# A change to a kernel

A Trainium2 kernel in raw Bass. Each change is traced through the code before it is run; then its result is given, and at the end why.

## The inputs

From the reference program:

~~~python
D_MODEL = 1024
BATCH = 1
SEQ = 2048
DEPTH = 1
DEC_BATCH = 8
DEC_SEQ = 4
PAST_LEN = 2048
PAGE_SIZE = 128
HEAD_DIM = 64
ATT_WIDTH = D_MODEL // 2
ATT_HEADS = ATT_WIDTH // HEAD_DIM
SSM_WIDTH = D_MODEL - ATT_WIDTH
SSM_CH = 16
SSM_GROUPS = SSM_WIDTH // SSM_CH
SSM_STATE = 64
DILATIONS = ((128, 1), (512, 4), (2048, 16))
MAX_SPAN = max(w for w, _ in DILATIONS)
Q_BLOCK = 128
FFN_HIDDEN = -(-8 * D_MODEL // (3 * 256)) * 256
N_MOD = 6
EPS = 1e-6
kernel_name = 'hymba_s5_longnet_decode_step'
~~~

The reference program's inputs, by name, type and shape:

~~~text
x_prompt: float32 [1, 2048, 1024]
x_sample: float32 [8, 4, 1024]
cache_k: float32 [1, 8, 2048, 8, 64]
cache_v: float32 [1, 8, 2048, 8, 64]
state_ssm_re: float32 [1, 8, 32, 64]
state_ssm_im: float32 [1, 8, 32, 64]
c_prompt: float32 [1, 1024]
c_sample: float32 [8, 1024]
norm1_g: float32 [1, 1024]
norm2_g: float32 [1, 1024]
w_ada: float32 [1, 1024, 6144]
b_ada: float32 [1, 6144]
w_in: float32 [1, 1024, 2048]
q_gain: float32 [1, 64]
k_gain: float32 [1, 64]
ssm_a_re: float32 [1, 32, 64]
ssm_a_im: float32 [1, 32, 64]
ssm_log_dt: float32 [1, 32]
ssm_b_re: float32 [1, 32, 64, 16]
ssm_b_im: float32 [1, 32, 64, 16]
ssm_c_re: float32 [1, 32, 16, 64]
ssm_c_im: float32 [1, 32, 16, 64]
ssm_d: float32 [1, 512]
w_glu: float32 [1, 512, 512]
attn_out_g: float32 [1, 512]
ssm_out_g: float32 [1, 512]
w_out: float32 [1, 1024, 1024]
w_gate: float32 [1, 1024, 2816]
w_up: float32 [1, 1024, 2816]
w_down: float32 [1, 2816, 1024]
~~~

## The kernel

This version passes the check below. Parts that the changes do not touch are left out, as marked.

~~~python
import concourse.bass as bass
from concourse import mybir
from contextlib import ExitStack
import math
F32 = mybir.dt.float32
F32R = mybir.dt.float32r
ALU = mybir.AluOpType
ACT = mybir.ActivationFunctionType
AX = mybir.AxisListType
D = 1024
SEQ = 2048
NB, TS = 8, 4
# ... lines 13 to 22 left out
KT = D // 128
# ... lines 24 to 64 left out
    def __init__(self, add, i=None, mult=0):
        self.add, self.i, self.mult = add, i, mult
# ... lines 67 to 85 left out
def lookahead(eng, ahead, behind, tiles, sections):
    ahead(Turn(0))
    def step(n):
        if n.i is not None or n.add + 1 < tiles:
            ahead(n + 1)
# ... lines 91 to 117 left out
def attention_parts(nc, t, const, P, M, sig, sample):
# ... lines 119 to 163 left out
    turn_index = {u: x for x, u in enumerate(turn_order)}
# ... lines 165 to 183 left out
    mask = [M.at(f"a_mask{i}", [128, 2 * QB], at) for i, at in enumerate((M.early + 43008, M.early + 44032, M.last + 28928))]
    with ExitStack() as banks:
        B = Pool_(nc, banks)
        s_ps = [[B.ps(f"a_s_ps{x}{y}", [128, 512]) for y in range(2)] for x in range(2)]
        t_ps = [B.ps(f"a_t_ps{x}", [128, 512]) for x in range(2)]
        o_ps = [B.ps(f"a_o_ps{x}", [128, 512]) for x in range(2)]
# ... lines 190 to 201 left out
    def turned_out(eng, move, u):
# ... lines 203 to 206 left out
        elif u[0] in ("q", "k"):
# ... lines 208 to 219 left out
    def pool_part(pool):
# ... lines 221 to 223 left out
        for i, (_, d) in enumerate(DILATIONS):
# ... lines 225 to 434 left out
def front_stage(nc, t, const, keep):
# ... lines 436 to 438 left out
    W2 = 2 * D
# ... lines 440 to 452 left out
    with ExitStack() as ctx:
        P = Pool_(nc, ctx, owner=keep["owner"])
        with ExitStack() as under:
            w_raw = [[under.enter_context(nc.sbuf_tensor(f"p_raw{a}{k}", [128, W2], F32)) for k in range(KT)] for a in range(2)]
            hT_raw = under.enter_context(nc.sbuf_tensor("p_hT_raw", [128, 2, 2, D], F32))
        w = [[P.sb(f"p_w{a}{k}", [128, W2], F32R) for k in range(KT)] for a in range(2)]
        homes["hT"] = nc.sbuf_base
        hT = P.sb("p_hT", [128, 2, 2, KT, 128], F32R)
        homes["A"] = nc.sbuf_base
        A = P.sb("p_scale", [128, D])
        B = P.sb("p_shift", [128, D])
# ... lines 464 to 476 left out
        ss = P.sb("p_ss", [128, 3])
# ... lines 478 to 481 left out
        homes["ab"] = nc.sbuf_base
        ab = P.sb("z_ab", [128, 2, 2, 16, 16])
        cin = P.sb("z_cin", [128, 4, ST])
        din = P.sb("z_din", [GROUPS, CH])
        dT = P.sb("z_dT", [CH, GROUPS])
        bA, bJ, b1, b2, bbA, bbJ, cA, cJ = (P.sb("z_" + v, [128, OCT, CH]) for v in ("bA", "bJ", "b1", "b2", "bbA", "bbJ", "cA", "cJ"))
        t1, t2, cm = (P.sb("z_" + v, [128, UG, LC + 1, CH]) for v in ("t1", "t2", "cm"))
        wA, wJ, cmJ = (P.sb("z_" + v, [128, UG, LC, CH]) for v in ("wA", "wJ", "cmJ"))
        wT = P.sb("z_wT", [128, 2, UG, 128])
        m_sb = P.sb("z_m", [CH, 2 * UG, 128])
        zeros = P.sb("z_zeros", [128, 128])
        first = P.sb("p_first", [128, 128])
        hT_ps = P.ps("p_hT_ps", [128, D])
        out_ps = P.ps("p_out_ps", [128, W2])
        psX = P.ps("p_psX", [128, 512])
        psY = P.ps("p_psY", [128, 512])
        M = const["memory"]
        u0 = M.at("y_u0", [128, HALF, LC, 128], homes["x"])
        ug = keep["ug"] = [M.at("y_ug0", [128, HALF, GB, LC, CH], homes["hT"] + 8192), None]
        uS = keep["uS"] = [M.at("y_uS0", [NB, GROUPS // 2, LC, CH], homes["A"]), None]
        zw0 = keep["zw0"] = M.at("y_zw0", [128, 2 * GB * 128], homes["ring"])
        t01 = keep["t01"] = M.at("y_t01", [128, 2, UG, NCH], homes["qk"])
        hin = keep["hin"] = M.at("y_hin", [128, 2, 4, ST], homes["ab"])
        keep["vu"] = vu
        for v in ("u0_loaded", "w0_loaded", "t01_loaded", "hin_loaded", "uS0_moved", "us_zeroed", "grouped"):
            keep[v] = P.sem("y_" + v)
        sm = vu[:, SUM].rearrange("p (j g) -> p j g", g=GROUPS)
        prm = vu[0:GROUPS, 768:1024].rearrange("p (j n) -> p j n", n=ST)
        cs = h[0:NC, :]
        g0 = hT_raw[:, 1, 0]
        tab = ring[:, 0].rearrange("p (a g k) -> p a g k", a=2, g=UG)
        tt = ring[:, 1, 0:UG * NCH].rearrange("p (g k) -> p g k", g=UG)
        ident, eps, sgn, nsgn = (const[v] for v in ("ident", "eps", "sgn", "nsgn"))
        pw, rho8, z = keep["pw"], keep["rho8"], t["zc"]
        (ARE, AIM, LDT, TRE, TH, K, R, SIN, SINH, COS, A1R, A1I, RHO, DEN, F1, F2, FR, FI, E8R, E8I, X1, X2, DT, NR) = range(24)
        d_ada = [P.sem(f"p_dada{k}") for k in range(KT)]
        d_win = [P.sem(f"p_dwin{k}") for k in range(KT)]
        d_pair = P.sem2("p_dpair")
        (d_c, d_prm, d_ba, d_mst, d_g, d_x, d_qk, d_v, d_u, d_sA, d_sg, d_zc, d_zw, d_zm) = (
            P.sem("p_" + v) for v in ("dc", "dprm", "dba", "dmst", "dg", "dx", "dqk", "dv", "du", "dsA", "dsg",
                                      "dzc", "dzw", "dzm"))
        d_ba0, d_gain, d_oct, d_zero, d_zt = (const["pool_" + v] for v in ("bias", "gain", "octet", "zero", "table"))
# ... lines 524 to 532 stand in the diff
        block = ctx.enter_context(nc.Block())
        w_ada_v = t["w_ada"]
        b_ada_v = t["b_ada"].rearrange("(o n) -> o n", o=1)
        def load_mod_bias(eng, r):
            for c in range(4):
                n = r * W2 + c * 512
                eng.dma_start(mod[32 * c:32 * c + NC, :], b_ada_v[:, n:n + 512].broadcast_to([NC, 512])).then_inc(d_ba if r else d_ba0, 16)
        def store_mod(eng, r):
            for c in range(4):
                n = r * W2 + c * 512
                eng.dma_start(t["mod"][:, n:n + 512], mod[32 * c:32 * c + NC, :]).then_inc(d_mst, 16)
        def load_octet(eng, o):
            gs = slice(o * OCT, (o + 1) * OCT)
            for dst, (top, bottom) in ((bA, ("ssm_b_re", "ssm_b_im")), (bJ, ("ssm_b_im", "ssm_b_re"))):
                for part, name in enumerate((top, bottom)):
                    eng.dma_start(dst[part * ST:(part + 1) * ST], t[name][gs].rearrange("g n c -> n g c")).then_inc(d_oct, 16)
            for j, name in enumerate(("ssm_c_re", "ssm_c_im", "ssm_c_im", "ssm_c_re")):
                eng.dma_start(cin[:, j, :], t[name][gs].rearrange("g c n -> (g c) n")).then_inc(d_oct, 16)
        @block.sync
        def _(sp):
            for k in range(KT):
                sp.dma_start(w_raw[1][k][:, :], w_ada_v[k * 128:(k + 1) * 128, 0:W2]).then_inc(d_ada[k], 16)
                if k == 1:
                    sp.dma_start(x[:, :], t["x_prompt"][at(0), :]).then_inc(d_x, 16)
                    sp.dma_start(g0, t["norm1_g"].rearrange("(o n) -> o n", o=1).broadcast_to([128, D])).then_inc(d_g, 16)
            for k in range(KT):
                sp.dma_start(w_raw[0][k][:, :], t["w_in"][k * 128:(k + 1) * 128, :]).then_inc(d_win[k], 16)
            def load_x(n):
                sp.wait_ge(partial, n)
                sp.dma_start(x[0:rows(n), :], t["x_sample"] if n == LAST else t["x_prompt"][at(n), :]).then_inc(d_x, 16)
            def load_pair(j):
                r, k = 1 + j // KT, j % KT
                if j:
                    sp.wait_ge(s_pair, j)
                for f in range(2):
                    sp.dma_start(ring[:, f, :], w_ada_v[k * 128:(k + 1) * 128, r * W2 + f * D:r * W2 + (f + 1) * D]).then_inc(d_pair[f], 16)
            def zc_block(u):
                return z[u // 4], (u % 4) * UG
            sp.wait_ge(added, 1)
            store_mod(sp, 0)
            load_x(1)
            load_pair(0)
            def load_u0(half, ks):
                first, end = (half * NCH // HALF + ks.start) * LC, (half * NCH // HALF + ks.stop) * LC
                if half == 0:
                    sp.wait_ge(hTp, T)
# ... lines 579 to 598 left out
            for n in range(LAST):
# ... lines 600 to 626 left out
                if n == LAST - 2:
                    load_modulation(sp, t, A[0:NS, :], 1, d_sA, True)
                    load_modulation(sp, t, B[0:NS, :], 0, d_sA, True)
                    sp.wait_ge(hTp, LAST)
# ... lines 631 to 645 left out
            sp.wait_ge(keep["us_zeroed"], 1)
            for s in range(TS):
                sp.dma_start(uS[0][:, :, TS + s, :], vu[s:NS:TS, AW:AW + SW // 2].rearrange("b (g c) -> b g c", c=CH)).then_inc(keep["uS0_moved"], 16)
            sp.wait_ge(qk_gained, T)
            sp.dma_start(t["q"][at(LAST), :], qk[0:NS, 0:AW]).then_inc(d_qk, 16)
            sp.dma_start(t["k_new"], qk[0:NS, AW:2 * AW]).then_inc(d_qk, 16)
            sp.wait_ge(d_zt, 16 * UNITS)
            sp.wait_ge(d_zw, 16 * UNITS)
            sp.dma_start(zw0[:, :], z[0][:, Z_W:Z_M]).then_inc(keep["w0_loaded"], 16)
            sp.wait_ge(d_mst, 64 * 3)
            sp.wait_ge(d_zc, 32 * UNITS)
            sp.wait_ge(d_zm, 16 * LC * UNITS // 2)
            sp.wait_ge(d_qk, 32 * T)
            sp.dma_start(t01[:, :, :, :], z[0][:, Z_T:Z_COLS].rearrange("p (a g k) -> p a g k", a=2, g=GB)[:, :, 0:UG, :]).then_inc(keep["t01_loaded"], 16)
            sp.wait_ge(v_out, T)
            sp.dma_start(t["v_new"], vu[0:NS, 0:AW]).then_inc(d_v, 16)
            keep["v_stored"] = (d_v, 16 * T)
        @block.scalar
        def _(act):
            act.dma_start(cs[0:1, :], t["c_prompt"]).then_inc(d_c, 16)
            act.dma_start(cs[1:NC, :], t["c_sample"]).then_inc(d_c, 16)
            for j, name in enumerate(("ssm_a_re", "ssm_a_im")):
                act.dma_start(prm[:, 2 * j:2 * j + 2, :], t[name].unsqueeze(1).broadcast_to([GROUPS, 2, ST])).then_inc(d_prm, 16)
            act.dma_start(sm[:, LDT, :], t["ssm_log_dt"].rearrange("(o n) -> o n", o=1).broadcast_to([128, GROUPS])).then_inc(d_prm, 16)
            act.wait_ge(d_c, 32)
            act.activation(cs, cs, ACT.Silu).then_inc(s_silu, 1)
            act.wait_ge(d_prm, 16 * 3)
            act.activation(sm[:, DT, :], sm[:, LDT, :], ACT.Exp).then_inc(s_dt, 1)
            act.wait_ge(s_th, 1)
            act.activation(sm[:, RHO, :], sm[:, TRE, :], ACT.Exp).then_inc(s_rho, 1)
            act.activation(rho8[:, :], sm[:, TRE, :], ACT.Exp, scale=float(LC)).then_inc(s_rho, 1)
            act.wait_ge(s_th, 2)
            act.activation(sm[:, SIN, :], sm[:, R, :], ACT.Sin).then_inc(s_sin, 1)
            act.activation(sm[:, SINH, :], sm[:, R, :], ACT.Sin, scale=0.5).then_inc(s_sin, 1)
            def norm(n):
                r = rows(n)
                act.wait_ge(d_x, 16 * (n + 1))
                if n == 0:
                    act.wait_ge(s_cTp, 1)
                else:
                    act.wait_ge(hTp, n)
                if n == LAST:
# ... lines 688 to 695 stand in the diff
                act.wait_ge(hTp, n + 1)
                if n >= 2:
                    act.wait_ge(um, n - 1)
                if n == 1:
                    act.wait_ge(scaled, 1)
                act.activation(hT[:, n % 2, 0, :, 0:r], hT_ps[:, :].rearrange("p (k n) -> p k n", n=128)[:, :, 0:r], ACT.Copy).then_inc(hT_hi, 1)
            def rounded(k):
                act.wait_ge(d_win[k], 16)
                act.wait_ge(s_mm, k + 1)
                act.activation(w[1][k][:, :], w_raw[0][k][:, :], ACT.Copy).then_inc(w_hi, 1)
            def turned_weights(u):
                act.wait_ge(s_wt, u + 1)
                act.wait_ge(d_zw, 16 * u)
                act.activation(wT[:, :, :, :].rearrange("p a g c -> p (a g c)"), psY[:, :], ACT.Copy).then_inc(s_wTo, 1)
            def out_v(n):
                r = rows(n)
                act.wait_ge(vm, n + 1)
                if n:
                    act.wait_ge(d_v, 16 * n)
                act.activation(vu[0:r, 0:AW], out_ps[0:r, D:D + AW], ACT.Copy).then_inc(v_out, 1)
            def out_u(n):
                r = rows(n)
                act.wait_ge(um, n + 1)
                if n:
                    act.wait_ge(d_u, 16 * n)
                act.activation(vu[0:r, AW:D], out_ps[0:r, D + AW:2 * D], ACT.Copy).then_inc(u_out, 1)
            norm(0)
            rounded(0)
            act.wait_ge(spread, 1)
            act.activation(B[:, :], out_ps[:, 0:D], ACT.Copy).then_inc(s_B, 1)
            for k in range(1, 3):
                rounded(k)
            turned(0)
            for k in range(3, KT):
                rounded(k)
            norm(1)
            for n in range(T):
                r = rows(n)
                if n + 1 == LAST:
                    norm(LAST)
                if n == LAST:
                    turned_weights(n - 1)
                act.wait_ge(qkm, n + 1)
                if n:
                    act.wait_ge(d_qk, 32 * n)
                act.activation(qk[0:r, :], out_ps[0:r, 0:2 * AW], ACT.Square).then_inc(qk_sq, 1)
                if n + 1 < T:
                    turned(n + 1)
                act.wait_ge(qk_ss, n + 1)
                act.activation(hss[0:r, 1, :], hss[0:r, 0, :], ACT.Sqrt, scale=1.0 / HD, bias=eps[0:r, :]).then_inc(qk_root, 1)
# ... lines 746 to 752 left out
                else:
# ... lines 754 to 759 left out
                    for j, name in enumerate(("state_ssm_re", "state_ssm_im", "state_ssm_im", "state_ssm_re")):
# ... lines 761 to 763 left out
        def _(pe):
# ... lines 765 to 793 left out
            for c in range(4):
                mm = pe.matmul(out_ps[:, c * 512:(c + 1) * 512], first[32 * c:32 * c + 32, :], mod[32 * c:32 * c + 32, :], start=True, stop=True)
            mm.then_inc(spread, 1)
# ... lines 797 to 806 left out
            def turn(n):
                r = rows(n)
                pe.wait_ge(normed, n + 1)
                if n:
                    pe.wait_ge(hT_lo, n)
                for k in range(KT):
                    mm = pe.transpose(hT_ps[:, k * 128:k * 128 + r], h[0:r, k * 128:(k + 1) * 128], ident[0:r, 0:r])
                mm.then_inc(hTp, 1)
            def product(n, c, k):
                out = out_ps[:, c * 512:(c + 1) * 512]
                for i, (a, b) in enumerate(((0, 1), (0, 0), (1, 1))):
                    mm = pe.matmul(out, hT[:, n % 2, a, k, :], w[b][k][:, c * 512:(c + 1) * 512],
                                   start=(k == 0 and i == 0), stop=(k == KT - 1 and i == 2))
                if k == KT - 1 and c:
                    mm.then_inc((None, qkm, vm, um)[c], 1)
            def turn_w(u):
                pe.wait_ge(s_w, 2 * u + 2)
                if u == 0:
                    pe.wait_ge(s_cT, 1)
                else:
                    pe.wait_ge(s_m, u)
                if u % 4 == 0 and u:
                    pe.wait_ge(s_small, u // 4 + 1)
                for a, v in enumerate((wA, wJ)):
                    for g in range(UG):
                        mm = pe.transpose(psY[:, (a * UG + g) * 128:(a * UG + g + 1) * 128], v[:, g].rearrange("p s c -> p (s c)"), ident[:, :])
                mm.then_inc(s_wt, 1)
            def toeplitz(u):
                pe.wait_ge(s_wTo, u + 1)
                pe.wait_ge(s_cm, 2 * u + 1)
                if u % 4 == 3 and u + 1 < UNITS:
                    turn_c(u // 4 + 1, psY[:, 256:512])
                for g in range(UG):
                    mm = pe.matmul(psY[0:CH, g * 128:(g + 1) * 128], bbA[:, UG * (u % 4) + g, :], cm[:, g, 0:LC, :].rearrange("p s c -> p (s c)"),
                                   start=True, stop=True)
                mm.then_inc(s_mp, 1)
            def between(n, i):
                if PAIRS0 <= n < PAIRS1:
                    pair((n - PAIRS0) * TILE_PAIRS + i)
                if i == 1 and n + 1 < T:
                    turn(n + 1)
                if i == (0 if n == LAST else 1):
# ... lines 849 to 858 stand in the diff
                    if cs_[0] == 2 and k == KT - 3:
                        turn(1)
            for n in range(1, T):
                pe.wait_ge(hT_lo, n + 1)
                for i, c in enumerate((0, 1, 3, 2) if n == LAST else range(4)):
                    pe.wait_ge((qk_normed, qk_normed, v_out, u_out)[c], n)
                    for k in range(KT):
                        product(n, c, k)
                    between(n, i)
        @block.vector
        def _(dve):
            st = Steps(dve, s_dve)
            s_ = lambda j: sm[:, j, :]
            mul = lambda o, a, b: dve.tensor_tensor(o, a, b, ALU.mult)
            add = lambda o, a, b: dve.tensor_tensor(o, a, b, ALU.add)
            sub = lambda o, a, b: dve.tensor_tensor(o, a, b, ALU.subtract)
            dve.memset(mod[:, :], 0.0).then_inc(cleared, 1)
            dve.memset(pw[:, 0, :, 0:1], 1.0)
            dve.memset(pw[:, 1, :, 0:1], 0.0)
            st.link(dve.memset(cT[:, :, :], 0.0))
            dve.wait_ge(s_cTp, 1)
            dve.tensor_copy(cT[:, :, 0:NC], psY[:, 0:KT * NC].rearrange("p (k n) -> p k n", n=NC)).then_inc(s_cT, 1)
            dve.wait_ge(s_prmT, 1)
            dve.tensor_copy(sm[:, ARE:AIM + 1, :], hT_ps[:, 0:2 * GROUPS].rearrange("p (a g) -> p a g", a=2)).then_inc(s_taken, 1)
            dve.wait_ge(s_taken, 1)
            dve.wait_ge(s_dt, 1)
            mul(s_(TRE), s_(DT), s_(ARE)).then_inc(s_th, 1)
            st.link(mul(s_(TH), s_(DT), s_(AIM)))
            st.link(dve.tensor_scalar(s_(X1), s_(TH), 1.0 / (2 * math.pi), ROUND, ALU.mult, ALU.add))
            st.link(dve.tensor_scalar(s_(K), s_(X1), -ROUND, None, ALU.add))
            st.link(dve.scalar_tensor_tensor(s_(X1), s_(K), -TWO_PI_HI, s_(TH), ALU.mult, ALU.add))
            st.link(dve.scalar_tensor_tensor(s_(X2), s_(K), -TWO_PI_LO, s_(X1), ALU.mult, ALU.add))
            dve.tensor_scalar(s_(R), s_(X2), 3.1415925, -3.1415925, ALU.min, ALU.max).then_inc(s_th, 1)
            mul(s_(F1), s_(ARE), s_(ARE))
            st.link(mul(s_(F2), s_(AIM), s_(AIM)))
            st.link(add(s_(DEN), s_(F1), s_(F2)))
            dve.wait_ge(s_sin, 2)
            dve.wait_ge(s_rho, 2)
            st.link(mul(s_(X1), s_(SINH), s_(SINH)))
            st.link(dve.tensor_scalar(s_(COS), s_(X1), -2.0, 1.0, ALU.mult, ALU.add))
            mul(s_(A1R), s_(RHO), s_(COS))
            st.link(mul(s_(A1I), s_(RHO), s_(SIN)))
# ... lines 901 to 905 left out
            dve.reciprocal(s_(X2), s_(DEN))
            mul(s_(K), s_(A1I), s_(ARE))
            st.link(mul(s_(R), s_(NR), s_(AIM)))
            add(s_(F1), s_(F1), s_(F2))
            st.link(sub(s_(K), s_(K), s_(R)))
            mul(fri[:, 0, :], s_(F1), s_(X2))
            st.link(mul(fri[:, 1, :], s_(K), s_(X2)))
            def cmul(outr, outi, ar, ai, br, bi, q):
                mul(q[0], ar, br)
                mul(q[1], ai, bi)
                mul(q[2], ar, bi)
                st.link(mul(q[3], ai, br))
                sub(outr, q[0], q[1])
                return add(outi, q[2], q[3])
            for m in (1, 2, 4):
                q = [qk[:, j * 128:j * 128 + GROUPS * m].rearrange("p (g m) -> p g m", m=m) for j in range(4)]
                st.link(cmul(pw[:, 0, :, m + 1:2 * m + 1], pw[:, 1, :, m + 1:2 * m + 1], pw[:, 0, :, 1:m + 1], pw[:, 1, :, 1:m + 1],
                             bc(pw[:, 0, :, m:m + 1], [128, GROUPS, m]), bc(pw[:, 1, :, m:m + 1], [128, GROUPS, m]), q))
            q = [qk[:, j * GROUPS:(j + 1) * GROUPS] for j in range(4)]
            st.link(cmul(s_(E8R), s_(E8I), s_(COS), s_(SIN), s_(COS), s_(SIN), q))
            st.link(cmul(s_(X1), s_(X2), s_(E8R), s_(E8I), s_(E8R), s_(E8I), q))
            st.link(cmul(ep[:, 0, 0, :], ep[:, 0, 1, :], s_(X1), s_(X2), s_(X1), s_(X2), q))
            def squarings():
                q = [t1[:, :, :, :].rearrange("p g s c -> p (g s c)")[:, j * GROUPS:(j + 1) * GROUPS] for j in range(4)]
                for i in range(7):
                    er, ei = ep[:, i, 0, :], ep[:, i, 1, :]
                    last = cmul(ep[:, i + 1, 0, :], ep[:, i + 1, 1, :], er, ei, er, ei, q)
                    if i < 6:
                        st.link(last)
                last.then_inc(s_ep, 1)
                dve.wait_ge(s_ep, 1)
            def mod_out(r):
                if r == 0:
                    dve.wait_ge(s_mm, KT)
                    dve.wait_ge(d_ba0, 64)
                else:
                    dve.wait_ge(s_pair, KT * r)
                    dve.wait_ge(d_ba, 64 * r)
                add(mod[:, :], mod[:, :], psX[:, :]).then_inc(added, 1)
            def ahead(n):
                r = rows(n)
                dve.wait_ge(root, n + 1)
# ... lines 948 to 954 stand in the diff
                dve.wait_ge(hT_hi, n + 1)
                sub(hT[:, p, 1, :, 0:r], hT_ps[:, :].rearrange("p (k n) -> p k n", n=128)[:, :, 0:r],
                    hT[:, p, 0, :, 0:r].bitcast(F32)).then_inc(hT_lo, 1)
            def rest(k):
                dve.wait_ge(w_hi, k + 1)
                sub(w[0][k][:, :], w_raw[0][k][:, :], w[1][k][:, :].bitcast(F32)).then_inc(w_lo, 1)
            def octet(o, ps):
                gs = slice(o * OCT, (o + 1) * OCT)
                dve.wait_ge(d_oct, 128 * (o + 1))
                if o:
                    dve.wait_ge(s_mp, 4 * o)
                    dve.wait_ge(s_w, 8 * o)
                for s in range(LC):
                    dve.tensor_copy(pwR[:, :, :, s], pw[:, :, gs, LC - 1 - s])
                st.link(dve.tensor_scalar(bJ[:, :, :], bJ[:, :, :], nsgn[:, :], None, ALU.mult))
                fr, fi = (bc(fri[:, j, gs].unsqueeze(2), [128, OCT, CH]) for j in range(2))
                mul(b1[:, :, :], fr, bA[:, :, :])
                st.link(mul(b2[:, :, :], fi, bJ[:, :, :]))
                st.link(add(bbA[:, :, :], b1[:, :, :], b2[:, :, :]))
                mul(b1[:, :, :], fr, bJ[:, :, :])
                st.link(mul(b2[:, :, :], fi, bA[:, :, :]))
                sub(bbJ[:, :, :], b1[:, :, :], b2[:, :, :])
                dve.wait_ge(s_cTr, o + 1)
                if o == 0:
                    dve.tensor_copy(dT[:, :], hT_ps[0:CH, 128:128 + GROUPS])
                dve.tensor_scalar(cA[:, :, :].rearrange("p g c -> p (g c)"), ps[:, 0:128], sgn[:, :], None, ALU.mult)
                dve.tensor_scalar(cJ[:, :, :].rearrange("p g c -> p (g c)"), ps[:, 128:256], -1.0, None, ALU.mult).then_inc(s_small, 1)
                dve.wait_ge(s_small, o + 1)
            def unit(u):
                l = UG * (u % 4)
                gs, gg = slice(l, l + UG), slice(u * UG, (u + 1) * UG)
                pr, pi = (bc(pwR[:, a, gs, :].unsqueeze(3), [128, UG, LC, CH]) for a in range(2))
                xA, xJ = (bc(v[:, gs, :].unsqueeze(2), [128, UG, LC, CH]) for v in (bbA, bbJ))
                u1, u2 = t1[:, :, 0:LC, :], t2[:, :, 0:LC, :]
                dve.wait_ge(s_wt, u)
                mul(u1, pr, xA)
                st.link(mul(u2, pi, xJ))
                add(wA[:, :, :, :], u1, u2).then_inc(s_w, 1)
                dve.wait_ge(s_w, 2 * u + 1)
                mul(u1, pr, xJ)
                st.link(mul(u2, pi, xA))
                sub(wJ[:, :, :, :], u1, u2).then_inc(s_w, 1)
                dve.wait_ge(s_w, 2 * u + 2)
                pr, pi = (bc(pw[:, a, gg, :].unsqueeze(3), [128, UG, LC + 1, CH]) for a in range(2))
                yA, yJ = (bc(v[:, gs, :].unsqueeze(2), [128, UG, LC + 1, CH]) for v in (cA, cJ))
                mul(t1[:, :, :, :], pr, yA)
                st.link(mul(t2[:, :, :, :], pi, yJ))
                dve.wait_ge(d_zc, 32 * u)
                dve.wait_ge(s_mp, u)
                add(cm[:, :, :, :], t1[:, :, :, :], t2[:, :, :, :]).then_inc(s_cm, 1)
                dve.wait_ge(s_cm, 2 * u + 1)
                mul(u1, pr[:, :, 1:, :], yJ[:, :, 1:, :])
                st.link(mul(u2, pi[:, :, 1:, :], yA[:, :, 1:, :]))
                sub(cmJ[:, :, :, :], u1, u2).then_inc(s_cm, 1)
                dve.wait_ge(s_cm, 2 * u + 2)
            def toeplitz_out(u):
                j = UG * (u % 2)
                dve.wait_ge(s_mp, u + 1)
                if u >= 2 and u % 2 == 0:
                    dve.wait_ge(d_zm, 16 * LC * (u // 2))
                dve.tensor_copy(m_sb[:, j:j + UG, CH:], psY[0:CH, 0:UG * 128].rearrange("p (g x) -> p g x", x=128)[:, :, CH:])
                for g in range(UG):
# ... lines 1017 to 1030 stand in the diff
                rest(k)
            ahead(1)
            for n in range(T):
                r = rows(n)
                if n in (3, 5):
                    mod_out(1 if n == 3 else 2)
                if n + 1 == LAST:
                    dve.wait_ge(d_sA, 32)
                    dve.wait_ge(d_sg, 16)
                    dve.scalar_tensor_tensor(A[0:NS, :], A[0:NS, :], 1.0, h[0:NS, :], ALU.add, ALU.mult).then_inc(scaled, 1)
                    dve.wait_ge(scaled, 2)
                    ahead(LAST)
                if n == LAST:
                    toeplitz_out(n - 1)
                dve.wait_ge(qk_sq, n + 1)
                dve.tensor_reduce(hss[0:r, 0, :], qk[0:r, :].rearrange("p (a d) -> p a d", d=HD), AX.X, ALU.add).then_inc(qk_ss, 1)
                if n + 1 < T:
                    remainder(n + 1)
                dve.wait_ge(qk_root, n + 1)
                dve.reciprocal(hss[0:r, 2, :], hss[0:r, 1, :]).then_inc(qk_inv, 1)
                dve.wait_ge(qk_inv, n + 1)
                dve.tensor_tensor(qk[0:r, :].rearrange("p (a d) -> p a d", d=HD),
                                  out_ps[0:r, 0:2 * AW].rearrange("p (a d) -> p a d", d=HD),
                                  hss[0:r, 2, :].unsqueeze(2).broadcast_to([r, 2 * HEADS, HD]), ALU.mult).then_inc(qk_normed, 1)
                if n + 2 < LAST:
                    ahead(n + 2)
                if 1 <= n < LAST:
                    toeplitz_out(n - 1)
                if n % 4 == 0 and 0 < n < UNITS:
                    octet(n // 4, psY[:, 256:512])
                if n < UNITS:
                    unit(n)
                if n == 0:
                    squarings()
        @block.gpsimd
        def _(pool):
            st = Steps(pool, s_pool)
            pool.dma_start(din[:, :], t["ssm_d"].rearrange("(g c) -> g c", c=CH)).then_inc(d_gain, 16)
            for j, name in enumerate(("q_gain", "k_gain")):
                pool.dma_start(gqk[:, j * HD:(j + 1) * HD], t[name].rearrange("(o n) -> o n", o=1).broadcast_to([128, HD])).then_inc(d_gain, 16)
            pool.wait_ge(cleared, 1)
            load_mod_bias(pool, 0)
# ... lines 1073 to 1129 left out
            for n in range(T):
                if n == LAST:
                    pool.wait_ge(normed, T)
# ... lines 1133 to 1149 left out
def state_space_stage(nc, t, const, keep):
# ... lines 1151 to 1155 left out
    with ExitStack() as ctx:
# ... lines 1157 to 1170 left out
        kept(homes["hT"], 0)
        uS = [keep["uS"][0], P.sb("y_uS1", [NB, GROUPS // 2, LC, CH])]
        kept(homes["hT"] + 8192, 8192)
# ... lines 1174 to 1213 left out
        def wait_tables(eng, g):
# ... lines 1215 to 1217 left out
            elif g == T_FIRST:
                eng.wait_ge(d_t2, 16)
            elif g == 2 * T_FIRST:
                eng.wait_ge(d_t[0], 16)
            elif j == 0:
# ... lines 1223 to 1234 left out
        def store_tails(sp):
            for j, name in enumerate(("ssm_re_sample", "ssm_im_sample")):
                sp.dma_start(states(name), hsT[:, :, j * ST:(j + 1) * ST]).then_inc(const["tails_stored"], 16)
            for j, name in enumerate(("ssm_re_prompt", "ssm_im_prompt")):
# ... lines 1239 to 1241 left out
        def _(sp):
# ... lines 1243 to 1248 left out
            def load_tables(g0, g1, sem):
                dst, src = (v.rearrange("p (a g k) -> p a g k", a=2, g=GB)[:, :, g0:g1, :] for v in (zc[:, 0, Z_T:Z_COLS], t["zc"][0, :, Z_T:Z_COLS]))
# ... lines 1251 to 1317 left out
        def _(pe):
# ... lines 1319 to 1333 left out
            def inputs(g):
                if g == 0:
                    pe.wait_ge(keep["w0_loaded"], 16)
                elif g % GB == 0:
# ... lines 1338 to 1423 left out
def sample_slots(M, P):
    slots = []
    for x, at in enumerate((M.held, M.late, M.late + S_SLOT)):
# ... lines 1427 to 1440 left out
def sample_attention_parts(nc, t, const, P, M, sig):
# ... lines 1442 to 1460 left out
    with ExitStack() as banks:
        B = Pool_(nc, banks)
        ps_t = [B.ps(f"b_ps_t{x}", [128, 512]) for x in range(3)]
        ps_s = [B.ps(f"b_ps_s{x}", [128, 512]) for x in range(3)]
        ps_p = B.ps("b_ps_p", [128, 512])
        ps_o = B.ps("b_ps_o", [128, 512])
# ... lines 1467 to 1543 left out
    def pe_part(pe, merge):
# ... lines 1545 to 1560 left out
        def scores(n):
# ... lines 1562 to 1565 left out
            for b, (c0, c1) in enumerate(BANKS):
# ... lines 1567 to 1645 left out
    def dve_part(dve, merge):
# ... lines 1647 to 1656 left out
        for n in range(NB):
# ... lines 1658 to 1662 left out
            for b, (c0, c1) in enumerate(BANKS):
# ... lines 1664 to 1684 left out
            dve.reciprocal(rden[:, :], den[:, :]).then_inc(rd, 1)
# ... lines 1686 to 1692 left out
def merge_parts(nc, t, const, P, M, sig):
# ... lines 1694 to 1726 left out
    ss = P.sb("c_ss", [128, 2, 3, 3])
    with ExitStack() as banks:
        B = Pool_(nc, banks)
        ps_yT = B.ps("c_ps_yT", [128, 512])
        ps_glu = B.ps("c_ps_glu", [128, 512])
        ps_mT = B.ps("c_ps_mT", [128, D])
        ps_w = B.ps("c_ps_w", [128, D])
        ps_h = B.ps("c_ps_h", [128, D])
# ... lines 1735 to 1739 left out
    projected, x1_mul, h2_made, hT_lo = (sig["c_" + v] for v in ("proj", "x1m", "h2d", "hTl"))
    d_1 = sig["c_d1"]
    (halved, w_hi, w_lo, A2_made, y_turned, yT_hi, yT_lo, gap, expd, merged, glu_done, tanhd, ymd, squares, roots, recips, md, m_turned, mT_hi, mT_lo,
     x1_made, x1_square, x1_root, x1_recip, h2_mul, h_turned, hT_hi, s_fold, s_gap) = (P.sem("c_" + v) for v in (
         "halved", "whi", "wlo", "A2m", "yt", "yTh", "yTl", "gap", "expd", "merged", "glud", "tanhd", "ymd", "sq", "roots", "recips", "md", "mt",
# ... lines 1745 to 1774 left out
    def sp_part(sp):
        def load_piece(i):
            if is_direct(i):
                sp.wait_ge(sig["b_turned"], KEYS * NB)
            elif i >= RAW_C:
                sp.wait_ge(w_lo, ring(i) - RAW_C + 1)
# ... lines 1781 to 1808 left out
        def main(ffn):
# ... lines 1810 to 1830 left out
            for n in range(TILES):
                if n == 2:
                    sp.wait_ge(w_lo, PIECES_C)
# ... lines 1834 to 1851 left out
    def pool_part(pool):
        for n in range(TILES):
            pool.wait_ge(hT_lo, n + 1)
            pool.dma_start(t["h2T"][:, :, :, at(n)].rearrange("p a k n -> p (a k) n"),
                           h2T[n % 2][:, :, :, 0:rows(n)].rearrange("p a k n -> p (a k) n").bitcast(F32)).then_inc(d_h[n % 2], 16)
    def pe_part(pe):
# ... lines 1858 to 1866 left out
        def gates(n):
# ... lines 1868 to 1871 left out
            else:
                pe.wait_ge(w_lo, G_PIECES)
            terms = [(a, b, k) for a, b in ((0, 0), (0, 1), (1, 0)) for k in range(KS)]
            for i, (a, b, k) in enumerate(terms):
# ... lines 1876 to 1885 left out
        def project(n):
# ... lines 1887 to 1890 left out
            for i, (a, b) in enumerate(((0, 0), (1, 0), (0, 1))):
                if i == 1:
                    pe.wait_ge(mT_lo, n + 1)
                for k in range(KT):
                    if n == 0:
                        pe.wait_ge((w_hi, w_lo)[b], G_PIECES + k + 1)
# ... lines 1897 to 1903 left out
        def turn_h(n):
            r = rows(n)
            pe.wait_ge(h2_made, n + 1)
            if n:
                pe.wait_ge(hT_lo, n)
# ... lines 1909 to 1921 left out
    def act_part(act):
        def weights(i):
            landed(act, i)
            if i < G_PIECES:
                act.activation(piece_dst(i, 0), piece(i), ACT.Copy).then_inc(w_hi, 1)
            else:
# ... lines 1928 to 1933 left out
                act.activation(piece_dst(i, 0), piece(i), ACT.Copy, scale=gain[:, k:k + 1]).then_inc(w_hi, 1)
# ... lines 1935 to 1950 left out
        def x1_squares(n):
            r = rows(n)
            act.wait_ge(x1_made, n + 1)
            act.activation(junk[0:r, :], x[0:r, n % 2, :], ACT.Square, accum_out=ss[0:r, n % 2, 0, 2:3]).then_inc(x1_square, 1)
        def part_squares(n):
# ... lines 1956 to 1959 left out
            act.activation(junk[0:r, 0:AW], oa[0:r, n % 2, :], ACT.Square, accum_out=ss[0:r, n % 2, 0, 0:1]).then_inc(squares, 1)
            act.wait_ge(ymd, n + 1)
            act.activation(junk[0:r, AW:], ym[0:r, :], ACT.Square, scale=0.5, accum_out=ss[0:r, n % 2, 0, 1:2]).then_inc(squares, 1)
        def part_roots(n):
            r = rows(n)
            act.wait_ge(squares, 2 * n + 2)
            act.activation(ss[0:r, n % 2, 1, 0:2], ss[0:r, n % 2, 0, 0:2], ACT.Sqrt, scale=1.0 / AW, bias=const["eps"][0:r, :]).then_inc(roots, 1)
        def x1_roots(n):
            r = rows(n)
            act.wait_ge(x1_square, n + 1)
            act.activation(ss[0:r, n % 2, 1, 2:3], ss[0:r, n % 2, 0, 2:3], ACT.Sqrt, scale=1.0 / D, bias=const["eps"][0:r, :]).then_inc(x1_root, 1)
        def merge(n):
# ... lines 1972 to 1975 left out
            act.activation(m[0:r, 0:AW], oa[0:r, n % 2, :], ACT.Copy, scale=ss[0:r, n % 2, 2, 0:1]).then_inc(md, 1)
            act.activation(m[0:r, AW:], ym[0:r, :], ACT.Copy, scale=ss[0:r, n % 2, 2, 1:2]).then_inc(md, 1)
        def h_out(n):
# ... lines 1979 to 1982 left out
            act.activation(h2T[n % 2][:, 0, :, 0:r], by_k(ps_h, r), ACT.Copy).then_inc(hT_hi, 1)
# ... lines 1984 to 1989 left out
        def main(ffn):
# ... lines 1991 to 2001 left out
            for n in range(TILES):
                for f, i in ((gate_of, n + 1), (weigh, n + 2), (x1_squares, n - 1), (part_squares, n + 1), (x1_roots, n - 1), (part_roots, n + 1),
                             (merge, n + 1), (h_out, n - 1), (m_out, n + 1), (y_out, n + 3)):
                    if n == 0 and f in (gate_of, weigh, part_squares, part_roots, merge) or n == 1 and f is h_out:
                        continue
# ... lines 2007 to 2017 left out
    def dve_part(dve):
        def weights(i):
            dve.wait_ge(w_hi, i + 1)
            if i < G_PIECES:
                dve.tensor_tensor(piece_dst(i, 1), piece(i), piece_dst(i, 0).bitcast(F32), ALU.subtract).then_inc(w_lo, 1)
            else:
# ... lines 2024 to 2028 left out
                dve.scalar_tensor_tensor(piece_dst(i, 1), piece(i), gain[:, k:k + 1], piece_dst(i, 0).bitcast(F32), ALU.mult,
                                         ALU.subtract).then_inc(w_lo, 1)
# ... lines 2031 to 2042 left out
        def combine(n):
# ... lines 2044 to 2055 left out
            st.link(dve.reciprocal(big[:, :], big[:, :]))
# ... lines 2057 to 2069 left out
        def x1_inverse(n):
            r = rows(n)
            dve.wait_ge(x1_root, n + 1)
            dve.reciprocal(ss[0:r, n % 2, 2, 2:3], ss[0:r, n % 2, 1, 2:3]).then_inc(x1_recip, 1)
        def part_inverse(n):
            r = rows(n)
            dve.wait_ge(roots, n + 1)
            dve.reciprocal(ss[0:r, n % 2, 2, 0:2], ss[0:r, n % 2, 1, 0:2]).then_inc(recips, 1)
        def normed(n):
            r = rows(n)
            dve.wait_ge(x1_recip, n + 1)
            dve.scalar_tensor_tensor(h2[n % 2][0:r, :], x[0:r, n % 2, :], ss[0:r, n % 2, 2, 2:3], A2[0:r, mod(n)], ALU.mult, ALU.mult).then_inc(h2_mul, 1)
# ... lines 2082 to 2092 left out
        def h_rest(n):
            r = rows(n)
            dve.wait_ge(hT_hi, n + 1)
            dve.tensor_tensor(h2T[n % 2][:, 1, :, 0:r], by_k(ps_h, r), h2T[n % 2][:, 0, :, 0:r].bitcast(F32), ALU.subtract).then_inc(hT_lo, 1)
# ... lines 2097 to 2108 left out
        def main(ffn):
# ... lines 2110 to 2125 left out
            for n in range(TILES):
                if n == 0:
# ... lines 2128 to 2130 left out
                    continue
                for f, i in ((gated, n + 1), (combine, n + 2), (x1_inverse, n - 1), (part_inverse, n + 1), (normed, n - 1), (residual, n), (h_rest, n - 1),
                             (m_rest, n + 1), (y_rest, n + 3), (gaps, n + 3)):
                    if n == 1 and f is normed:
                        scale_gain(0, 128)
                        scale_gain(1, NS)
                    if n == 1 and f is h_rest:
                        continue
# ... lines 2139 to 2146 left out
            normed(LAST)
# ... lines 2148 to 2169 left out
def ffn_parts(nc, t, const, P, M, sig):
# ... lines 2171 to 2220 left out
    ws = [M.at(f"f_ws{x}", [128, 2, 1024], at, F32R) for x, at in enumerate((last, last + 8192, last + 16384, M.early + 16384))]
# ... lines 2222 to 2227 left out
    with ExitStack() as banks:
        B = Pool_(nc, banks)
        ps = [B.ps(f"f_ps{x}", [128, 512]) for x in range(8)]
    d_h = [P.sem(f"f_dh{k}") for k in range(KT)]
    d_raw = const["raw_loaded"]
    d_g, d_x, d_y, d_out = P.sem("f_dg"), P.sem("f_dx"), P.sem("f_dy"), P.sem("f_dout")
    (w_hi, w_lo, w_used, gated, upped, silued, product, a_hi, a_lo, down, turned, added) = (P.sem("f_" + v) for v in (
        "w_hi", "w_lo", "w_used", "gated", "upped", "silued", "product", "a_hi", "a_lo", "down", "scaled", "added"))
# ... lines 2236 to 2243 left out
    def sp_part(sp):
# ... lines 2245 to 2260 left out
        def main():
            for b in range(FB):
                for i in range(PIECES):
                    p = b * PIECES + i
                    if p >= RAW:
                        sp.wait_ge(w_lo, p - RAW + 1)
# ... lines 2267 to 2269 left out
                    if b == 0 and i == RAW - 1:
                        for j in range(2):
                            rows = (slice(0, 128), slice(96, 128))[j]
                            load_modulation(sp, t, gate2[j][rows, :], 5, d_g, j == 1)
# ... lines 2274 to 2284 left out
    def pool_part(pool):
# ... lines 2286 to 2301 left out
        for b in range(FB):
# ... lines 2303 to 2306 left out
            for h in range(2):
                if h:
                    load_x(b, 1)
                if is_last(b, h):
                    continue
                halves = 2 * b + h + 1
                pool.wait_ge(d_x, 16 * (halves + max(0, halves - 2 * FB + 2)))
                for j, (_, r) in enumerate(TILES[b]):
# ... lines 2315 to 2327 left out
    def pe_part(pe, merge):
# ... lines 2329 to 2346 left out
        def down_product(b, h, k, j):
            p = b * PIECES + UP_PIECES + h * HALF_PIECES + k // 2
            at = TILES[b][j][0]
            for x, (a, y) in enumerate(((0, 0), (0, 1), (1, 0))):
# ... lines 2351 to 2358 left out
        for b in range(FB):
            C = len(FCUTS[b])
            for n, c, u in units(b):
# ... lines 2362 to 2364 left out
                elif b:
                    pe.wait_ge(turned, tile_at(b - 1, 0, 3) + 1)
                if c == 0:
                    for j in range(2):
                        pe.wait_ge(w_lo, b * PIECES + 2 * n + j + 1)
                by_slice = u == UBASE[b]
                for j, k in ([(j, k) for k in range(KT) for j in range(2)] if by_slice else [(j, k) for j in range(2) for k in range(KT)]):
# ... lines 2372 to 2374 left out
                    for x, (a, y) in enumerate(((0, 0), (0, 1), (1, 0))):
# ... lines 2376 to 2383 left out
            for h in range(2):
                for q in range(HALF_PIECES):
# ... lines 2386 to 2388 left out
                    pe.wait_ge(w_lo, p + 1)
# ... lines 2390 to 2411 left out
        for j in range(4):
            for k in range(2 * BY_TILE, HC):
                pe.wait_ge(w_lo, (FB - 1) * PIECES + UP_PIECES + HALF_PIECES + k // 2 + 1)
                mm = down_product(FB - 1, 1, k, j)
            mm.then_inc(down, 1)
    def act_part(act):
        def rounded(p):
# ... lines 2419 to 2421 left out
            elif p == 3:
                act.wait_ge(sig["c_h2d"], TILES_C)
            act.activation(ws[p % SPLIT][:, 0], raw[:, p % RAW], ACT.Copy).then_inc(w_hi, 1)
# ... lines 2425 to 2465 left out
    def dve_part(dve):
        def rest(p):
            dve.wait_ge(w_hi, p + 1)
            dve.tensor_tensor(ws[p % SPLIT][:, 1], raw[:, p % RAW], ws[p % SPLIT][:, 0].bitcast(F32), ALU.subtract).then_inc(w_lo, 1)
        def scaled(b, h, j):
# ... lines 2471 to 2483 left out
        def main(merge):
            rest(3)
            dve.tensor_reduce(fold[:, :], const["ident"][:, :].rearrange("p (c i) -> p i c", c=4), AX.X, ALU.add).then_inc(fold_made, 1)
            for b in range(FB):
# ... lines 2488 to 2502 left out
                if b == 0:
                    dve.wait_ge(d_g, 32)
                for h in range(2):
# ... lines 2506 to 2509 left out
                    if is_last(b, h):
                        dve.wait_ge(d_x, 16 * (2 * FB + 2))
                        for j in LAST_ORDER:
                            scaled(b, h, j)
                            summed(b, h, j)
                    else:
                        for j in range(len(TILES[b])):
                            scaled(b, h, j)
# ... lines 2518 to 2644 left out
def kernel(**inputs):
# ... lines 2646 to 2656 left out
    for i, (name, shape, _) in enumerate(OUTS):
# ... lines 2658 to 2660 left out
    return tuple(r.results[0][f"out_{i}_dram"].reshape(shape) for i, (_, _, shape) in enumerate(OUTS))
~~~

## The check

Each version is built for the chip and then run in the instruction-level simulator with its race detector on. The run must end, and the outputs must be finite and agree with the reference within bounds. A version can fail by a data race, a semaphore race, a deadlock, NaN or inf, wrong values, a read of memory that it has not written, or a refusal by the build. The simulator fills memory that was never written with NaN and refuses most reads of bytes that still belong to an earlier tile.

## Change 1, to the kernel above

~~~diff
--- before.py
+++ after.py
@@ -524,9 +524,9 @@
         (cleared, s_silu, s_cTp, s_cT, s_mm, s_pair, added, s_prmT, s_dt, s_th, s_rho, s_sin, s_taken, s_cTr, s_small, spread, s_B) = (
             P.sem("p_" + v) for v in ("cleared", "silu", "cTp", "cT", "mm", "pair", "added", "prmT", "dt", "th", "rho", "sin",
                                       "taken", "cTr", "small", "spread", "sB"))
-        (scaled, w_hi, w_lo, squared, root, inverse, partial, normed, hTp, hT_hi, hT_lo, qkm, vm, um, qk_sq, qk_ss, qk_root,
+        (scaled, unit0, modulated0, w_hi, w_lo, squared, root, inverse, partial, normed, hTp, hT_hi, hT_lo, qkm, vm, um, qk_sq, qk_ss, qk_root,
          qk_inv, qk_normed, qk_gained, v_out, u_out) = (P.sem("p_" + v) for v in (
-             "scaled", "whi", "wlo", "squared", "root", "inverse", "partial", "normed", "hTp", "hThi", "hTlo", "qkm", "vm", "um",
+             "scaled", "early0", "mod0", "whi", "wlo", "squared", "root", "inverse", "partial", "normed", "hTp", "hThi", "hTlo", "qkm", "vm", "um",
              "qksq", "qkss", "qkroot", "qkinv", "qkn", "qkg", "vo", "uo"))
         (s_dve, s_pool, s_ep, s_w, s_cm, s_wt, s_wTo, s_mp, s_m, s_tab) = (P.sem("z_" + v) for v in (
             "dve", "pool", "ep", "w", "cm", "wt", "wTo", "mp", "m", "tab"))
@@ -688,8 +688,10 @@
                     act.wait_ge(scaled, 2)
                 act.activation(h[0:r, :], x[0:r, :], ACT.Square, accum_out=ss[0:r, 0:1]).then_inc(squared, 1)
                 act.wait_ge(squared, n + 1)
-                if n:
-                    act.wait_ge(partial, n)
+                if n == 1:
+                    act.wait_ge(unit0, 1)
+                elif n:
+                    act.wait_ge(partial, n - 1)
                 act.activation(ss[0:r, 1:2], ss[0:r, 0:1], ACT.Sqrt, scale=1.0 / D, bias=eps[0:r, :]).then_inc(root, 1)
             def turned(n):
                 r = rows(n)
@@ -849,10 +851,22 @@
                     turn_w(n - 1)
                 if i == (1 if n == LAST else 2):
                     toeplitz(n - 1)
+            def first_slice():
+                pe.wait_ge(scaled, 1)
+                pe.wait_ge(s_B, 1)
+                pe.wait_ge(hT_hi, 1)
+                pe.wait_ge(w_hi, 1)
+                for i, (a, b, ready) in enumerate(((0, 1, None), (0, 0, w_lo), (1, 1, hT_lo))):
+                    if i:
+                        pe.wait_ge(ready, 1)
+                    for c in range(4):
+                        pe.matmul(out_ps[:, c * 512:(c + 1) * 512], hT[:, 0, a, 0, :], w[b][0][:, c * 512:(c + 1) * 512], start=(i == 0), stop=False)
             turn(0)
-            pe.wait_ge(hT_lo, 1)
+            first_slice()
             for ks, cs_ in ((range(KT // 2), range(4)), (range(KT // 2, KT), range(2)), (range(KT // 2, KT), range(2, 4))):
                 for k in ks:
+                    if k == 0:
+                        continue
                     pe.wait_ge(w_lo, k + 1)
                     for c in cs_:
                         product(0, c, k)
@@ -948,7 +962,7 @@
                 dve.reciprocal(ss[0:r, 2:3], ss[0:r, 1:2]).then_inc(inverse, 1)
                 dve.wait_ge(inverse, n + 1)
                 dve.scalar_tensor_tensor(h[0:r, :], x[0:r, :], ss[0:r, 2:3], A[0:r, :], ALU.mult, ALU.mult).then_inc(partial, 1)
-                dve.wait_ge(partial, n + 1)
+                dve.wait_ge(partial, n)
                 add(h[0:r, :], h[0:r, :], B[0:r, :]).then_inc(normed, 1)
             def remainder(n):
                 r, p = rows(n), n % 2
@@ -1017,14 +1031,25 @@
                     last = dve.scalar_tensor_tensor(m_sb[:, j + g, 0:CH], ident[0:CH, 0:CH], dT[:, u * UG + g:u * UG + g + 1],
                                                     psY[0:CH, g * 128:g * 128 + CH], ALU.mult, ALU.add)
                 last.then_inc(s_m, 1)
+            def first_ahead():
+                dve.wait_ge(root, 1)
+                dve.reciprocal(ss[:, 2:3], ss[:, 1:2]).then_inc(inverse, 1)
+                dve.wait_ge(inverse, 1)
+                dve.wait_ge(d_g, 16)
+                dve.scalar_tensor_tensor(h[:, :], x[:, :], ss[:, 2:3], g0, ALU.mult, ALU.mult).then_inc(unit0, 1)
+            def first_normed():
+                dve.wait_ge(spread, 1)
+                dve.wait_ge(unit0, 1)
+                dve.scalar_tensor_tensor(h[:, :], out_ps[:, D:W2], 1.0, h[:, :], ALU.add, ALU.mult).then_inc(modulated0, 1)
+                dve.wait_ge(modulated0, 1)
+                dve.wait_ge(s_B, 1)
+                add(h[:, :], h[:, :], B[:, :]).then_inc(normed, 1)
             octet(0, hT_ps[:, 512:768])
+            first_ahead()
             mod_out(0)
-            dve.wait_ge(d_g, 16)
-            dve.wait_ge(spread, 1)
+            first_normed()
             dve.scalar_tensor_tensor(A[:, :], out_ps[:, D:W2], 1.0, g0, ALU.add, ALU.mult).then_inc(scaled, 1)
             dve.wait_ge(scaled, 1)
-            dve.wait_ge(s_B, 1)
-            ahead(0)
             rest(0)
             remainder(0)
             for k in range(1, KT):
~~~

### Trace

1. The diff, hunk by hunk.
 - Semaphores: `unit0` and `modulated0` are added to the names and to the strings ("early0", "mod0"), in matching positions.
 - ACT `norm`: the wait before the Sqrt becomes `unit0 >= 1` for n == 1 and `partial >= n - 1` for n >= 2.
 - PE: `first_slice()` issues the k = 0 products of tile 0 into the four banks of `out_ps`; the main loop skips k = 0.
 - DVE `ahead(n)`: its own wait becomes `partial >= n`.
 - DVE: `first_ahead` and `first_normed` replace `ahead(0)`; they touch `ss`, `h`, `x`, `g0`, `out_ps[:, D:W2]`, `B`, and the semaphores `inverse`, `unit0`, `modulated0`, `normed`.

2. Semaphore list. Left side: `scaled, unit0, modulated0, w_hi, ...`; right side: `"scaled", "early0", "mod0", "whi", ...`. Both insertions sit at positions 2 and 3, so every later name keeps its string. This closes.

3. Who increments `partial` now? Previously `ahead(0)` gave 1, `ahead(1)` gave 2, and generally `ahead(n)` gave n + 1. The call `ahead(0)` is deleted. `first_ahead` ends in `.then_inc(unit0, 1)`, and `first_normed` increments `modulated0` and `normed`. Neither touches `partial`. So `ahead(1)` brings it to 1, `ahead(2)` to 2, and `ahead(n)` to n. Every consumer of `partial` has to move down by one.
 - `ahead(n)`: `dve.wait_ge(partial, n)` is met by its own product. Correct.
 - `norm(n)`: for n = 2, `partial >= 1` means `ahead(1)` has read `ss`; for n = 1, `unit0` means the tile 0 product is done. Correct.
 - `inverse`: `first_ahead` gives 1, `ahead(1)` gives 2 and waits for 2. Correct.
 - `normed`: `first_normed` gives 1, so `turn(0)` with `normed >= 1` and `ahead(1)` giving 2 still match.

4. Is there another consumer, on SP? The unchanged lines read:
 `def load_x(n):` / `sp.wait_ge(partial, n)` / `sp.dma_start(x[0:rows(n), :], ...).then_inc(d_x, 16)`.
 No hunk covers them. In the old numbering `partial >= 1` for n = 1 meant that `ahead(0)` had read `x`. In the new numbering `partial >= 1` means that `ahead(1)` has made its product from `x`, the very tile that `load_x(1)` is to load. Does anything give `partial` a 1 earlier?

5. Following n = 1. SP: `sp.wait_ge(added, 1)`, `store_mod(sp, 0)`, then `load_x(1)`, which waits for `partial >= 1`. DVE: `ahead(1)` begins with `dve.wait_ge(root, 2)`. ACT: `root` reaches 2 only through the Sqrt of `norm(1)`, and `norm(1)` begins with `act.wait_ge(d_x, 32)`. The prologue on SP issues one load of `x`, so `d_x` is 16; the second 16 comes from `load_x(1)`. The cycle is SP (`partial`) -> DVE (`root`) -> ACT (`d_x`) -> SP. All three values are fixed numbers, so no schedule escapes it. An extra incrementer of `partial` in the left-out Pool lines is not to be supposed: in the base version DVE's wait of `partial >= n + 1`, right after its own product, needs its own increment to be the one that satisfies it.

6. Does anything fail before that point? `first_ahead` precedes `mod_out(0)` and needs `root >= 1`. `norm(0)` needs `d_x >= 16` and `s_cTp >= 1`, both met in the prologue, and it does not wait on `mod`. `g0` is waited with `d_g >= 16`. `h` was written by the Square of `norm(0)`, and `root` follows `squared`, so the overwrite of `h` by `first_ahead` is ordered after it. No stall or race here.

7. `first_normed`: it waits for `spread`, which the last spreading matmul raises; the matmuls complete in program order, as the Trainium skill's TensorE page states. It reads `out_ps[:, D:W2]`, banks 2 and 3 of that tensor, while ACT copies `out_ps[:, 0:D]`, banks 0 and 1, into `B`. Different banks, so no collision. The in-place product raises `modulated0`, and the add waits for it and for `s_B`. One tensor input is PSUM and the other SBUF, which is legal. Afterwards `scaled` is made from `out_ps` and `g0`, as before.

8. `first_slice`: do the matmuls overwrite `out_ps` while it is being read? PE waits for `scaled >= 1` (banks 2 and 3 read; it comes later in the DVE stream than the `modulated0` product, whose completion DVE itself has waited for) and `s_B >= 1` (banks 0 and 1 read). Operand readiness:
 - i = 0 uses `hT[:, 0, 0]` after `hT_hi >= 1` and `w[1][0]` after `w_hi >= 1`.
 - i = 1 adds `w[0][0]` after `w_lo >= 1`.
 - i = 2 adds `hT[:, 0, 1]` after `hT_lo >= 1`.
 `start=(i == 0)` clears each of the four banks once, and no other group is open in them. The later `product(0, c, k)` with k >= 1 has start False and accumulates; k = 7 stops. The sums are whole.

9. Order against progress: DVE runs `rest(0)` (needs `w_hi >= 1`, from `rounded(0)`, which comes before ACT's wait on `spread`) and then `remainder(0)` (needs `hT_hi >= 1`, from `turned(0)` after `hTp >= 1`). Nothing there waits on `first_slice`. Tile 0's beginning therefore runs.

10. Where the machine stops. ACT finishes the rounding of the weights and enters `norm(1)` with `d_x` at 16, waiting for 32. DVE finishes its `rest(k)` loop and sits in `ahead(1)` at `root >= 2`. SP sits in `load_x(1)`. PE, in tile 0's loop, reaches `turn(1)` at `normed >= 2` and stops too. `load_pair(0)`, behind `load_x(1)` on SP, is never issued.

11. Weighing. The new early slice and the split normalisation close on their waits. The renumbering of `partial` was carried into `norm` and `ahead` but not into `load_x`, and that leaves a three-engine cycle on every schedule, met at tile 1 before any output is complete. The forecast is a hang.

Verdict before the run: it deadlocks (chance of passing: 2 in 100).

### Result

The version deadlocked.

~~~text
DeadlockException: Deadlock detected!
simulate(): machine quiescent with 19 timeline(s) still parked — deadlock:
  core 0 I-1127: parked on SemWait { wait: SyncWait { sync_type: semaphore, id: 185, ant_name: Some("p_normed"), wait_mode: sem_ge_imm, wait_value: Some(2), wait_reg: None }, receive_overhead_ns: 12 }
  core 0 I-123: parked on SemWait { wait: SyncWait { sync_type: semaphore, id: 184, ant_name: Some("p_partial"), wait_mode: sem_ge_imm, wait_value: Some(1), wait_reg: None }, receive_overhead_ns: 0 }
  core 0 I-3349: parked on SemWait { wait: SyncWait { sync_type: semaphore, id: 182, ant_name: Some("p_root"), wait_mode: sem_ge_imm, wait_value: Some(2), wait_reg: None }, receive_overhead_ns: 7 }
[cut]
~~~

## Trying a fix

Steps 4 and 5 found this fault: I-123 is SP's `p_partial` >= 1 from `load_x(1)`, I-3349 DVE's `p_root` >= 2 in `ahead(1)`, and I-1127 PE's `p_normed` >= 2 in `turn(1)`. The list is cut. The repair must give `load_x` the same numbering as `norm`.

~~~diff
--- before.py
+++ after.py
@@ -559,5 +559,8 @@
                 sp.dma_start(w_raw[0][k][:, :], t["w_in"][k * 128:(k + 1) * 128, :]).then_inc(d_win[k], 16)
             def load_x(n):
-                sp.wait_ge(partial, n)
+                if n == 1:
+                    sp.wait_ge(unit0, 1)
+                else:
+                    sp.wait_ge(partial, n - 1)
                 sp.dma_start(x[0:rows(n), :], t["x_sample"] if n == LAST else t["x_prompt"][at(n), :]).then_inc(d_x, 16)
             def load_pair(j):
~~~

`unit0` >= 1 follows the Square and the product that read `x` for tile 0, so `load_x(1)` may overwrite it and `d_x` reaches 32. For later tiles `partial` >= n - 1 marks the product of tile n - 1. The new risk is that `load_pair(0)` now follows `added` and `unit0` alone, no longer the product after `scaled`; an earlier reader of `ring`, or another use of `partial`, could stand in left-out lines. Neither seems likely. Chance of passing: 88 in 100.

The patched version passed the check.

The run confirms that the old count in `load_x` caused the hang; the patched version was not run on a chip. The patch cures the fault and gives up nothing of the change. Raising `partial` in `first_ahead`, with the old counts restored in `norm` and `ahead`, would also give `load_x` and `norm` one numbering. The forecast's remark on `ring` and other uses of `partial` guessed at left-out lines.

## Why change 1 failed

The rule comes from the code: a wait for a count keeps its meaning only while the same event supplies that count. In the passing kernel `ahead(0)` made the first increment of `partial` after reading tile 0 of `x`, and that let `load_x(1)` overwrite the tile. A chip (not run) would hang too: the code leaves every wait in the ring unsatisfiable.

The trace in hindsight. The forecast was right, and by the real cause. Steps 4 and 5 decide the case and hold. The message bears out step 10 for the parked waits of SP, DVE and PE; ACT's stop on `d_x` rests on the code. Step 5 argued about the left-out Pool lines from the base version's own DVE wait, and the parked `p_partial` at 1 confirms that nothing else raised it. Step 6 took `s_cTp` as met although the PE lines that raise it are left out. The simulator's pass of the patched version, which keeps `first_slice` and the split normalisation, agrees with steps 7 to 9, and with step 3 on the shifted counts in `norm` and `ahead`.

To carry over. When a change moves the first increment of a counting semaphore to a new name, list every wait on the old name on every engine, including waits in functions the diff does not touch, and check the first trip of each against the shifted count.
